# A change to a kernel

A Trainium2 kernel in Tile. Each change is traced through the code before it is run; then its result is given, and at the end why.

## The inputs

From the reference program:

~~~python
D_MODEL = 1024
BATCH = 1
SEQ = 512
DEPTH = 2
GRID_W = 64
CTX_LEN = 256
ROPE_BASE = 10000.0
LN_EPS = 1e-6
RMS_EPS = 1e-6
RET_HEADS = 4
RET_HEAD_DIM = 128
RET_WIDTH = RET_HEADS * RET_HEAD_DIM
RET_CHUNK = 128
MLA_HEADS = 4
MLA_Q_RANK = 384
MLA_KV_RANK = 256
MLA_NOPE = 128
MLA_ROPE = 64
MLA_V = 128
MLA_WIDTH = MLA_HEADS * MLA_V
ATTN_BLOCK = 128
LRU_WIDTH = 512
LRU_BLOCKS = 8
LRU_BLOCK = LRU_WIDTH // LRU_BLOCKS
LRU_C = 8.0
LRU_CONV = 4
SSD_HEADS = 8
SSD_HEAD_DIM = 64
SSD_WIDTH = SSD_HEADS * SSD_HEAD_DIM
SSD_GROUPS = 2
SSD_STATE = 128
SSD_CONV = 4
SSD_CHUNK = 128
SSD_XBC = SSD_WIDTH + 2 * SSD_GROUPS * SSD_STATE
N_BRANCH = 4
BRANCH_WIDTH = 512
D_FF = 2816
FFN_CONV = 3
DEEPNORM_ALPHA = (2 * DEPTH) ** 0.25
DEEPNORM_BETA = (8 * DEPTH) ** -0.25
IN_SPLITS = (N_BRANCH * D_MODEL, RET_WIDTH, RET_WIDTH, RET_WIDTH, RET_WIDTH, MLA_Q_RANK, MLA_KV_RANK, MLA_ROPE, LRU_WIDTH, LRU_WIDTH, SSD_WIDTH, SSD_XBC, 2 * SSD_HEADS)
IN_WIDTH = sum(IN_SPLITS)
~~~

The reference program's inputs, by name, type and shape:

~~~text
x: float32 [1, 512, 1024]
c: float32 [1, 1024]
ctx: float32 [1, 256, 1024]
c_ctx: float32 [1024]
ada_w: float32 [2, 1024, 6144]
ada_b: float32 [2, 6144]
w_in: float32 [2, 1024, 9424]
ret_decay: float32 [2, 2, 4]
ret_gn_w: float32 [2, 512]
ret_gn_b: float32 [2, 512]
mla_q_norm: float32 [2, 384]
mla_w_uq: float32 [2, 384, 768]
mla_kv_norm: float32 [2, 256]
mla_w_ukv: float32 [2, 256, 1024]
lru_conv_w: float32 [2, 4, 512]
lru_conv_b: float32 [2, 512]
lru_gate_w: float32 [2, 2, 2, 8, 64, 64]
lru_gate_b: float32 [2, 2, 2, 512]
lru_lambda: float32 [2, 2, 512]
ssd_conv_w: float32 [2, 4, 1024]
ssd_conv_b: float32 [2, 1024]
ssd_dt_bias: float32 [2, 2, 8]
ssd_a_log: float32 [2, 2, 8]
ssd_d: float32 [2, 8]
ssd_norm_w: float32 [2, 512]
w_branch: float32 [2, 4, 512, 1024]
w_out: float32 [2, 1024, 1024]
ln1_w: float32 [2, 1024]
ln1_b: float32 [2, 1024]
ffn_w_up: float32 [2, 1024, 5632]
ffn_conv_w: float32 [2, 3, 5632]
ffn_conv_b: float32 [2, 5632]
ffn_w_down: float32 [2, 2816, 1024]
ln2_w: float32 [2, 1024]
ln2_b: float32 [2, 1024]
~~~

## The kernel

This version passes the check below. Parts that the changes do not touch are left out, as marked.

~~~python
import numpy as np
import concourse.bass as bass
import concourse.tile as tile
from concourse import mybir
F32 = mybir.dt.float32
F32R = mybir.dt.float32r
AF = mybir.ActivationFunctionType
ALU = mybir.AluOpType
AX = mybir.AxisListType
PSUM = bass.MemoryType.PSUM
DRAM = bass.MemoryType.DRAM
P = 128
D = 1024
DEPTH = 2
SEQ = 512
CTX = 256
T = CTX + SEQ
NT = T // P
D_FF = 2816
NF = D_FF // P
LN_EPS = 1e-6
RMS_EPS = 1e-6
ALPHA = (2 * DEPTH) ** 0.25
RET_SCALE = 128 ** -0.5
MLA_SCALE = 192 ** -0.5
GELU_C = (2.0 / np.pi) ** 0.5
SEG_C = (0, CTX)
SEG_L = (CTX, SEQ)
N_SLOT = 32
N_SLOT_FF = 22
N_HALF = 14
_CO = {}
_n = 0
for _name, _w in (("ident", 128), ("cosr", 256), ("sinr", 256), ("cosm", 128), ("sinm", 128), ("posf", 128), ("posb", 128), ("mu", 128), ("ml", 128), ("rowf", 128), ("rowb", 128), ("col", 2), ("sel", 2)):
    _CO[_name] = (_n, _w)
    _n += _w
NCONST = _n
_PO = {}
# ... lines 39 to 42 left out
NPV = _n
NPR = 48
TCOPT = dict(schedule_with_timeline_sim=False)
def MARK(nc, name):
    pass
def trunk(tc, xin, cc, const, pv, pr, rows, ada_b, ada_w, w_in, w_uq, w_ukv, w_lg, w_br, w_out, w_up, w_dn, out):
    nc = tc.nc
    uid = [0]
    def nm(p):
        uid[0] += 1
        return f"{p}{uid[0]}"
    from contextlib import ExitStack
    with ExitStack() as ctx:
        E = ctx.enter_context
        cp = E(tc.tile_pool(name="cp", bufs=1))
        lp = E(tc.tile_pool(name="lp", bufs=1))
        sm = E(tc.tile_pool(name="sm", bufs=4))
        tp = E(tc.tile_pool(name="tp", bufs=4))
        wp = E(tc.tile_pool(name="wp", bufs=3))
        hp = E(tc.tile_pool(name="hp", bufs=16))
        cur = []
        dp = E(tc.tile_pool(name="dp", bufs=1, space=DRAM))
        pg = E(tc.tile_pool(name="pg", bufs=4, space=PSUM))
        pc = E(tc.tile_pool(name="pc", bufs=4, space=PSUM))
        act, dve, pool, pe, sy = nc.scalar, nc.vector, nc.gpsimd, nc.tensor, nc.sync
        def S(dt=F32, w=T):
            return cur[-1].tile([P, w], dt, tag="q" if w == 512 and len(cur) == 2 else "s", name=nm("s"), **({"bufs": N_HALF} if w == 512 and len(cur) == 2 else {}))
        def G():
            return pg.tile([P, 512], F32, tag="g", name=nm("g"))
        def C():
            return pc.tile([P, 512], F32, tag="c", name=nm("c"))
        def small(n, tag="sm", dt=F32):
            return sm.tile([P, n], dt, tag=tag, name=nm(tag))
        def T256(dt=F32, tag="t"):
            return tp.tile([P, 256], dt, tag=tag, name=nm("t"), bufs=3 if tag == "t" else 4)
        def tt(o, a, b, op):
            dve.tensor_tensor(out=o, in0=a, in1=b, op=op)
        def ts(o, a, s1, op0, s2=None, op1=None):
            if s2 is None:
                dve.tensor_scalar(out=o, in0=a, scalar1=s1, scalar2=None, op0=op0)
            else:
                dve.tensor_scalar(out=o, in0=a, scalar1=s1, scalar2=s2, op0=op0, op1=op1)
        def stt(o, a, s, b, op0, op1):
            dve.scalar_tensor_tensor(out=o, in0=a, scalar=s, in1=b, op0=op0, op1=op1)
        MUL, ADD, SUB, MAX, MIN = ALU.mult, ALU.add, ALU.subtract, ALU.max, ALU.min
        cst = cp.tile([P, NCONST], F32, name="cst")
        sy.dma_start(out=cst, in_=const)
        def K(name):
            o, w = _CO[name]
            return cst[:, o:o + w]
# ... lines 93 to 97 left out
        identr = cp.tile([16, 16], F32R, name="identr")
        act.copy(identr, ident[0:16, 0:16])
        nhalf = cp.tile([P, 16], F32, name="nhalf")
        dve.memset(nhalf, -0.5)
        def rpow(o, a):
            pool.tensor_tensor(out=o, in0=a, in1=nhalf[:, 0:a.shape[-1]], op=ALU.pow)
        def unit(ap, f=1024, shape=None):
            with tc.high_priority(offset=300):
                raw = wp.tile([P, 1024], F32, tag="wr", name=nm("wr"))
                sy.dma_start(out=raw[:, 0:f], in_=ap[:, 0:f])
                hi = wp.tile([P, 1024], F32R, tag="wh", name=nm("wh"))
                act.copy(hi[:, 0:f], raw[:, 0:f])
                lo = wp.tile([P, 1024], F32R, tag="wl", name=nm("wl"))
                tt(lo[:, 0:f], raw[:, 0:f], hi[:, 0:f].bitcast(F32), SUB)
            if shape is None:
                return hi, lo
            a, b = shape
            return (hi[:, 0:f].rearrange("p (a b) -> p a b", a=a), lo[:, 0:f].rearrange("p (a b) -> p a b", a=a))
        def split(src, hi, lo):
            act.copy(hi, src)
            tt(lo, src, hi.bitcast(F32), SUB)
        def mm3(o, sh, sl, mh, ml, start, stop):
            pe.matmul(o, lhsT=sh, rhs=mh, start=start, stop=False)
            pe.matmul(o, lhsT=sh, rhs=ml, start=False, stop=False)
            pe.matmul(o, lhsT=sl, rhs=mh, start=False, stop=stop)
        def fm(wh, wl, nk, x, segs):
            res = []
            for off, n in segs:
                ps = G()
                for k in range(nk):
                    xh, xl = x[k]
                    mm3(ps[:, 0:n], wh[:, k, :], wl[:, k, :], xh[:, off:off + n], xl[:, off:off + n], k == 0, k == nk - 1)
                res.append((ps, off, n))
            return res
# ... lines 132 to 151 left out
        def log1p_of(o, u, n):
            w = S()
            d, r, s, s2, h = (w[:, i * n:(i + 1) * n] for i in range(5))
            ts(d, u, 2.0, ADD)
            dve.reciprocal(r, d)
            tt(s, u, r, MUL)
            tt(s2, s, s, MUL)
            ts(h, s2, 2.0 / 17.0, MUL, 2.0 / 15.0, ADD)
            for k in (13, 11, 9, 7, 5, 3, 1):
                tt(h, h, s2, MUL)
                ts(h, h, 2.0 / k, ADD)
            tt(o, h, s, MUL)
        def exp_negabs(o, x, n):
            stt(o, x, -1.0, x, MUL, MIN)
            act.activation(out=o, in_=o, func=AF.Exp)
        cct = cp.tile([P, 16], F32, name="cct")
# ... lines 168 to 171 left out
        sc = cp.tile([P, 8, 4], F32R, name="sc")
# ... lines 173 to 175 left out
        modc = [cp.tile([P, 4, 2, 8], F32, name=f"modc{l}") for l in range(DEPTH)]
        modr = [dp.tile([2, 2, 2, 512], F32, name=f"modr{l}") for l in range(DEPTH)]
        sel = K("sel")
        MODV = {0: 0, 1: 1, 3: 2, 4: 3}
        def ada_block(l, b):
            r5 = sm.tile([5, 512], F32, tag="row", name=nm("r5"), bufs=2)
# ... lines 182 to 201 left out
            else:
                pe.matmul(p2[0:2, :], lhsT=sel[0:5, :], rhs=r5, start=True, stop=True)
                g2 = sm.tile([2, 512], F32, tag="row", name=nm("g2"), bufs=2)
                act.copy(g2, p2[0:2, :])
                sy.dma_start(out=modr[l][0 if vec == 2 else 1, :, half, :], in_=g2)
        def ada_all(l, blocks):
            for b in blocks:
                ada_block(l, b)
                yield
        def drain(g, n=10 ** 9):
            for _ in range(n):
                if next(g, "end") == "end":
                    return
        def ln_stats(halves, eps=LN_EPS):
            st = sm.tile([P, 2, 6], F32, tag="st", name=nm("st"))
            for i, h in enumerate(halves):
                dve.bn_stats(st[:, i, :], h)
            mv = small(2, "mv")
            dve.bn_aggr(mv, st)
            rs = small(2, "rs")
            ts(rs[:, 0:1], mv[:, 1:2], eps, ADD)
            rpow(rs[:, 1:2], rs[:, 0:1])
            return mv[:, 0:1], rs[:, 1:2]
        def to_hT(l, which, pair, xh, hT):
            strm = 1 if pair == 0 else 0
            t0 = 2 * pair * P
# ... lines 228 to 239 left out
        def new_hT():
            return [(hp.tile([P, T], F32R, tag="h", name=nm("hh")), hp.tile([P, T], F32R, tag="h", name=nm("hl"))) for _ in range(8)]
        def normalise(halves, dst):
            mu, rs = ln_stats(halves)
            for h, d in zip(halves, dst):
                ts(d, h, mu, SUB, rs, MUL)
        def load_gate(l, which, s):
            bc = {}
            for h in range(2):
                bc["g", s, h] = S(w=512)
                sy.dma_start(out=bc["g", s, h], in_=modr[l][which, s, h:h + 1, :].to_broadcast([P, 512]))
            return bc
        def load_bc(l, which):
            bc = load_gate(l, which, 0)
            for i, n in enumerate("wb"):
                for h in range(2):
                    t = S(w=512)
                    sy.dma_start(out=t, in_=rows[l, 2 * which + i:2 * which + i + 1, 512 * h:512 * (h + 1)].to_broadcast([P, 512]))
                    bc[n, h] = t
            return bc
# ... lines 260 to 297 left out
        def conv(ps, dst, wcol, bcol, taps):
            left = (taps - 1) // 2
            for p, off, n in ps:
                act.activation(out=dst[:, off:off + n], in_=p[:, 0:n], func=AF.Identity, bias=bcol, scale=wcol(left))
                for k in range(taps):
                    s = k - left
                    if s == 0:
                        continue
                    a, b = max(0, -s), n - max(0, s)
                    stt(dst[:, off + a:off + b], p[:, a + s:b + s], wcol(k), dst[:, off + a:off + b], MUL, ADD)
        def layer_prep(l):
            q = {}
            v = lp.tile([P, NPV], F32, tag="pv", name=nm("pv"))
            sy.dma_start(out=v, in_=pv[l])
            r = lp.tile([P, NPR], F32, tag="pr", name=nm("pr"))
            sy.dma_start(out=r, in_=pr[l:l + 1, :].to_broadcast([P, NPR]))
            def V(name, a=0, b=None):
                o, w = _PO[name]
                return v[:, o + a:o + (w if b is None else b)]
# ... lines 317 to 324 left out
            lg = lp.tile([P, 8], F32, tag="lgr", name=nm("lgr"))
# ... lines 326 to 329 left out
            l4 = lp.tile([P, 16], F32, tag="l4", name=nm("l4"))
# ... lines 331 to 333 left out
            gb = lp.tile([P, 16], F32, tag="gb", name=nm("gb"))
# ... lines 335 to 337 left out
            gn = lp.tile([P, 8], F32, tag="gn", name=nm("gn"))
# ... lines 339 to 341 left out
            scw = lp.tile([P, 40], F32, tag="scw", name=nm("scw"))
# ... lines 343 to 345 left out
            fcg = lp.tile([P, 88], F32, tag="fcg", name=nm("fcg"))
# ... lines 347 to 350 left out
            a = lp.tile([P, 1, 16], F32, tag="sa", name=nm("sa"))
            act.activation(out=a[:, 0, :], in_=r[:, 24:40], func=AF.Exp)
            ts(a[:, 0, :], a[:, 0, :], -1.0, MUL)
            q["a"] = a
            q["dskip"] = r[:, 40:48]
            return q
        def retention(q, W, hT, full):
            lg = q["lg"]
            dm = S(w=512).rearrange("p (a b) -> p a b", a=4)
            qd = [S(w=512).rearrange("p (a o b) -> p a o b", a=4, o=1) for _ in range(2)]
            kd = lp.tile([P, 8], F32, tag="kd", name=nm("kd"))
            cd = lp.tile([P, 8], F32, tag="cd", name=nm("cd"))
            for h in range(4):
# ... lines 364 to 368 left out
                tt(dm[:, h, :], t[:, 0:P], t[:, P:256], ADD)
                for d, rn in ((0, "rowf"), (1, "rowb")):
                    act.activation(out=qd[d][:, h, 0, :], in_=K(rn), func=AF.Exp, scale=lg[:, 4 * d + h:4 * d + h + 1])
                    act.activation(out=kd[:, 4 * d + h:4 * d + h + 1], in_=K("col")[:, d:d + 1], func=AF.Exp, scale=lg[:, 4 * d + h:4 * d + h + 1])
            ts(kd, kd, RET_SCALE, MUL)
            act.activation(out=cd, in_=lg, func=AF.Exp, scale=128.0)
            outs = []
            toks = list(range(NT))
            qch = toks if full else toks[2:]
            V = q["V"]
            vv = {}
            for h in range(4):
                us = [(unit(W(), shape=(4, 256)), 4) for _ in range(2)]
                ps = tm(us, 256, hT, (1, 2, 0))
                qs, ks = S(), S()
                q3 = qs.rearrange("p (a b) -> p a b", a=6)
# ... lines 385 to 389 left out
                if h % 2 == 0:
                    us = [(unit(W(), shape=(4, 256)), 4) for _ in range(2)]
                    ps = tm(us, 256, hT, (1, 2, 0))
                    for j in range(2):
                        t = S()
# ... lines 395 to 398 left out
                wh, wl = unit(W(), shape=(8, 128))
                gps = fm(wh, wl, 8, hT, [SEG_L] + ([SEG_C] if full else []))
                gs = S()
                for p, off, n in gps:
                    act.activation(out=gs[:, off:off + n], in_=p[:, 0:n], func=AF.Tanh, scale=0.5)
                    stt(gs[:, off:off + n], gs[:, off:off + n], 1.0, p[:, 0:n], ADD, MUL)
                for x3 in (q3, k3):
                    m = S(w=512).rearrange("p (a c b) -> p a c b", a=4, c=2)
                    x4 = x3[:, 2:6, :].rearrange("p a (c b) -> p a c b", c=2)
                    sin1 = sinr[:, :, 0, :]
                    tt(m[:, :, 0, :], x4[:, :, 1, :], sin1, MUL)
                    tt(m[:, :, 1, :], x4[:, :, 0, :], sin1, MUL)
                    tt(x4, x4, cosr.to_broadcast([P, 4, 2, 64]), MUL)
# ... lines 412 to 414 left out
                for src, dst in ((k3, kT), (q3, qT)):
                    for c0, cn in ((2, 4), (0, 2)):
                        if not full and c0 == 0:
                            continue
                        ps = C()
# ... lines 420 to 448 left out
                mv = sm.tile([P, 6, 2], F32, tag="mvr", name=nm("mvr"))
                rs = sm.tile([P, 2, 6], F32, tag="rsr", name=nm("rsr"))
                for c0, cn in ((2, 4),) + (((0, 2),) if full else ()):
# ... lines 452 to 480 left out
                    cs = slice(c0 * P, (c0 + cn) * P)
                    t = S(w=512)
                    act.activation(out=t[:, 0:cn * P], in_=yT[:, 0:cn * P], func=AF.Identity, bias=q["gn"][:, 4 + h:5 + h], scale=q["gn"][:, h:h + 1])
                    tt(gs[:, cs], gs[:, cs], t[:, 0:cn * P], MUL)
                    split(gs[:, cs], oT[0][:, cs], oT[1][:, cs])
                outs.append(oT)
            return outs
        def mla_proj(q, W, hT, full):
            V = q["V"]
            dt = lp.tile([P, 6, 16], F32, tag="dt", name=nm("dt"))
            a = {}
            b = {}
            for p in range(3):
                a[p] = S().rearrange("p (a b) -> p a b", a=2)
                b[p] = S().rearrange("p (a b) -> p a b", a=2)
            qp = (1, 2, 0) if full else (1, 2)
            us = [(unit(W(), shape=(4, 256)), 4) for _ in range(2)]
            ps = tm(us, 256, hT, qp)
            for p in qp:
                act.copy(a[p][:, :, 0:256], ps[p])
            us = [(unit(W(), 832, shape=(4, 208)), 4) for _ in range(2)]
            ps = tm(us, 208, hT, (1, 2, 0))
            for p in (1, 2, 0):
                if p in qp:
# ... lines 505 to 511 left out
            ss = sm.tile([P, 3, 12], F32, tag="ss", name=nm("ss"))
# ... lines 513 to 522 left out
            for p in range(3):
                for t in range(2):
                    i = 2 * p + t
                    if p in qp:
                        ts(a[p][:, t, :], a[p][:, t, :], ss[:, 2, i:i + 1], MUL)
                    ts(b[p][:, t, 0:256], b[p][:, t, 0:256], ss[:, 2, 6 + i:7 + i], MUL)
            lat = {}
            for name, src, nk, ps_, vn in (("kv", b, 2, (1, 2, 0), "kvn"), ("q", a, 3, qp, "qn")):
                for k in range(nk):
                    hi, lo = S(F32R), S(F32R)
                    lat[name, k] = (hi, lo)
                    for grp in ((1, 2), (0,)):
                        if grp[0] not in ps_:
                            continue
                        ps = C()
# ... lines 538 to 546 left out
            for p in (1, 2, 0):
# ... lines 548 to 562 left out
                ps = C()
                for t in range(2):
                    pe.transpose(ps[:, t * P:(t + 1) * P], z[:, t, 64:192], ident)
                    pe.transpose(ps[:, (2 + t) * P:(3 + t) * P], z[:, t, 0:128], ident)
                act.copy(kA[:, 2 * p * P:(2 * p + 2) * P], ps[:, 0:256])
                act.copy(kB[:, 2 * p * P:(2 * p + 2) * P], ps[:, 256:512])
            return lat, (kA, kB), dt
        def mla_core(q, WQ, WK, lat, kr, full):
            outs = []
            qp = (1, 2, 0) if full else (1, 2)
            segs = [SEG_L] + ([SEG_C] if full else [])
            ql = [lat["q", k] for k in range(3)]
            kl = [lat["kv", k] for k in range(2)]
            qn = []
            for u in range(2):
                wh, wl = unit(WQ(u), 768, shape=(6, 128))
                for j in range(2):
                    t = S()
                    for ps, off, n in fm(wh[:, 3 * j:3 * j + 3, :], wl[:, 3 * j:3 * j + 3, :], 3, ql, segs):
                        act.copy(t[:, off:off + n], ps[:, 0:n])
                    qn.append(t)
            us = [(unit(WQ(2), 768, shape=(3, 256)), 3)]
            ps = tm(us, 256, ql, qp)
            qr = [S(), S()]
# ... lines 587 to 612 left out
            wkh, wkl = unit(WK(0), shape=(8, 128))
            wvh, wvl = unit(WK(1), shape=(2, 512))
            vps = {}
            vt = [None] * 4
            kn = [None] * 4
            for h in range(4):
                kn[h] = S()
# ... lines 620 to 622 left out
                    cs = slice(256 * (h // 2), 256 * (h // 2) + 256)
                    vps = tm([((wvh[:, :, cs], wvl[:, :, cs]), 2)], 256, kl, (1, 2, 0))
                    for j in range(2):
                        vt[h + j] = S().rearrange("p (a b) -> p a b", a=6)
                        for p in range(3):
                            act.copy(vt[h + j][:, 2 * p:2 * p + 2, :], vps[p][:, :, j * P:(j + 1) * P])
            for h in range(4):
                k_r = kr[h % 2]
                q_r = qr[h // 2]
                oT = (S(F32R), S(F32R))
                for grp in ((2, 3, 4, 5),) + (((0, 1),) if full else ()):
                    ops = C()
                    for gi, t in enumerate(grp):
# ... lines 636 to 639 left out
                        for i, (off, n) in enumerate(ksegs):
                            ps = G()
                            pe.matmul(ps[:, 0:n], lhsT=qn[h][:, qs], rhs=kn[h][:, off:off + n], start=True, stop=False)
                            pe.matmul(ps[:, 0:n], lhsT=q_r[:, qs], rhs=k_r[:, off:off + n], start=False, stop=True)
                            dve.tensor_reduce(out=mx[:, i:i + 1], in_=ps[:, 0:n], axis=AX.X, op=MAX)
                            sps.append((ps, off, n))
# ... lines 646 to 669 left out
                            pe.matmul(ops[:, gi * P:(gi + 1) * P], lhsT=vt[h][:, j, :], rhs=pT[:, j, :], start=j == 0, stop=j == nk - 1)
                    n = len(grp) * P
                    o = grp[0] * P
                    act.copy(oT[0][:, o:o + n], ops[:, 0:n])
                    tt(oT[1][:, o:o + n], ops[:, 0:n], oT[0][:, o:o + n].bitcast(F32), SUB)
                outs.append(oT)
            return outs
        def lru(q, W, WG, hT, full):
            V = q["V"]
            outs = []
            lo_ = 0 if full else CTX
            osl = slice(lo_, T)
            gm = None
            for f in range(4):
                wh, wl = unit(W(), shape=(8, 128))
                ps = fm(wh, wl, 8, hT, [SEG_C, SEG_L])
                u = S()
                conv(ps, u, lambda k: V("lcw", 4 * k + f, 4 * k + f + 1), V("lcb", f, f + 1), 4)
                wh, wl = unit(W(), shape=(8, 128))
                gps = fm(wh, wl, 8, hT, ([SEG_C] if full else []) + [SEG_L])
                gg, t = S(), S()
                for p, off, n in gps:
                    act.copy(gg[:, off:off + n], p[:, 0:n])
                act.activation(out=t[:, osl], in_=gg[:, osl], func=AF.Square)
                ts(t[:, osl], t[:, osl], 0.044715, MUL, 1.0, ADD)
                tt(t[:, osl], t[:, osl], gg[:, osl], MUL)
                act.activation(out=t[:, osl], in_=t[:, osl], func=AF.Tanh, scale=GELU_C)
                stt(gg[:, osl], t[:, osl], 1.0, gg[:, osl], ADD, MUL)
                if f % 2 == 0:
                    gm = wp.tile([P, 1024], F32, tag="wr", name=nm("wg"))
                    sy.dma_start(out=gm, in_=WG(f // 2))
                g4 = gm.rearrange("p (a b) -> p a b", a=8)
                hh = []
                for d in range(2):
                    t0, t1, a_, = S(), S(), S()
                    for g, dst in ((0, t0), (1, t1)):
                        i = 4 * (f % 2) + 2 * d + g
                        j = 8 * d + 4 * g + f
                        for off, n in (SEG_C, SEG_L):
                            z = C()
                            pe.matmul(z[:, 0:n], lhsT=g4[:, i, :], rhs=u[:, off:off + n], start=True, stop=True)
                            act.activation(out=dst[:, off:off + n], in_=z[:, 0:n], func=AF.Tanh, scale=0.5, bias=q["gb"][:, j:j + 1])
                    c = 4 * d + f
                    nsp, psp = q["l4"][:, c:c + 1], q["l4"][:, 8 + c:9 + c]
                    act.activation(out=a_, in_=t0, func=AF.Exp, scale=nsp, bias=nsp)
                    act.activation(out=t0, in_=t0, func=AF.Tanh, scale=psp, bias=psp)
                    s = S()
                    tt(s, a_, a_, MUL)
                    stt(s, s, 1.0, t0, ADD, MUL)
                    act.activation(out=s, in_=s, func=AF.Sqrt, scale=0.25)
                    stt(t1, t1, 1.0, u, ADD, MUL)
                    tt(s, s, t1, MUL)
                    h_ = S()
                    if d == 0:
                        dve.tensor_tensor_scan(out=h_, data0=a_, data1=s, initial=0.0, op0=MUL, op1=ADD)
                    else:
                        dve.tensor_tensor_scan(out=h_[:, 0:CTX][:, ::-1], data0=a_[:, 0:CTX][:, ::-1], data1=s[:, 0:CTX][:, ::-1], initial=0.0, op0=MUL, op1=ADD)
                        dve.tensor_tensor_scan(out=h_[:, CTX:T][:, ::-1], data0=a_[:, CTX:T][:, ::-1], data1=s[:, CTX:T][:, ::-1], initial=h_[:, 0:1], op0=MUL, op1=ADD)
                    hh.append(h_)
                tt(hh[0][:, osl], hh[0][:, osl], hh[1][:, osl], ADD)
                stt(gg[:, osl], hh[0][:, osl], 0.5, gg[:, osl], MUL, MUL)
                oT = (S(F32R), S(F32R))
                split(gg[:, osl], oT[0][:, osl], oT[1][:, osl])
                outs.append(oT)
            return outs
        def ssd(q, W, hT, dt, full):
            V = q["V"]
            qch = list(range(6)) if full else [2, 3, 4, 5]
            dtt = lp.tile([P, 6, 16, 1], F32, tag="dtt", name=nm("dtt"))
            dt2 = dtt.rearrange("p c x o -> p c (x o)")
            w = S()
            x, e, lgp, dA = (w[:, i * 96:(i + 1) * 96] for i in range(4))
            x3 = x.rearrange("p (c x) -> p c x", c=6)
            tt(x3, dt, q["dtb"].rearrange("p (o x) -> p o x", o=1).to_broadcast([P, 6, 16]), ADD)
            exp_negabs(e, x, 96)
            log1p_of(lgp, e, 96)
# ... lines 746 to 748 left out
            ps = C()[:, 0:96].rearrange("p (c x) -> p c x", c=6)
            pe.matmul(ps[:, :, 0:8], lhsT=K("mu"), rhs=dA3[:, :, 0:8], start=True, stop=True)
            pe.matmul(ps[:, :, 8:16], lhsT=K("ml"), rhs=dA3[:, :, 8:16], start=True, stop=True)
            ac = lp.tile([P, 6, 16], F32, tag="ac", name=nm("ac"))
            dve.tensor_copy(ac, ps)
            ps = C()[:, 0:96].rearrange("p (c x) -> p c x", c=6)
            pe.matmul(ps[:, :, 0:8], lhsT=ident[:, P - 1:P].to_broadcast([P, P]), rhs=ac[:, :, 0:8], start=True, stop=True)
            pe.matmul(ps[:, :, 8:16], lhsT=ident[:, 0:1].to_broadcast([P, P]), rhs=ac[:, :, 8:16], start=True, stop=True)
            cdec = lp.tile([P, 6, 16, 1], F32, tag="cdec", name=nm("cdec"))
            wst = lp.tile([P, 6, 16, 1], F32, tag="wst", name=nm("wst"))
            eac = lp.tile([P, 6, 16, 1], F32, tag="eac", name=nm("eac"))
            w3 = wst.rearrange("p c x o -> p c (x o)")
            tt(w3, ps, ac, SUB)
            act.activation(out=cdec.rearrange("p c x o -> p c (x o)"), in_=ps, func=AF.Exp)
            act.activation(out=w3, in_=w3, func=AF.Exp)
            act.activation(out=eac.rearrange("p c x o -> p c (x o)"), in_=ac, func=AF.Exp)
            tt(w3, w3, dt2, MUL)
            acT = (sm.tile([16, T], F32R, tag="row", name=nm("acTh"), bufs=2), sm.tile([16, T], F32R, tag="row", name=nm("acTl"), bufs=2))
            for c0, cn in ((0, 3), (3, 3)):
                ps = C()
                for c in range(cn):
                    pe.transpose(ps[0:16, c * P:(c + 1) * P], ac[:, c0 + c, :], ident)
                cs = slice(c0 * P, (c0 + cn) * P)
                act.copy(acT[0][:, cs], ps[0:16, 0:cn * P])
                tt(acT[1][:, cs], ps[0:16, 0:cn * P], acT[0][:, cs].bitcast(F32), SUB)
            scw = q["scw"]
            ys = []
            for g in range(2):
                def xbc(i, segs):
                    wh, wl = unit(W(), shape=(8, 128))
                    ps = fm(wh, wl, 8, hT, segs)
                    u, t = S(), S()
                    conv(ps, u, lambda k: scw[:, 8 * k + i:8 * k + i + 1], scw[:, 32 + i:33 + i], 4)
                    sl = slice(segs[0][0], T)
                    act.activation(out=t[:, sl], in_=u[:, sl], func=AF.Tanh)
                    stt(u[:, sl], t[:, sl], 1.0, u[:, sl], ADD, MUL)
                    return u
# ... lines 786 to 795 left out
                for c0, cn in ((2, 4),) + (((0, 2),) if full else ()):
                    ps = C()
                    for c in range(cn):
                        cs = slice((c0 + c) * P, (c0 + c + 1) * P)
                        pe.matmul(ps[:, c * P:(c + 1) * P], lhsT=bT[:, cs], rhs=cT[:, cs], start=True, stop=True)
                    for d, mk in ((0, "mu"), (1, "ml")):
                        tt(cb[d][:, c0:c0 + cn, :], ps[:, 0:cn * P].rearrange("p (a b) -> p a b", a=cn), K(mk).rearrange("p (o b) -> p o b", o=1).to_broadcast([P, cn, P]), MUL)
                xt = [S().rearrange("p (a b) -> p a b", a=3) for _ in range(2)]
                for i in range(2):
                    xT = xbc(2 * g + i, both)
                    for s_ in range(2):
                        ps = C()
                        for c in range(3):
                            pe.transpose(ps[:, c * P:(c + 1) * P], xT[:, (3 * s_ + c) * P:(3 * s_ + c + 1) * P], ident)
                        act.copy(xt[s_][:, :, i * P:(i + 1) * P], ps[:, 0:384].rearrange("p (a b) -> p a b", a=3))
                st = []
                for d, order in ((0, (0, 1, 2, 3, 4, 5)), (1, (1, 0, 5, 4, 3, 2))):
                    sd = [S().rearrange("p (a b) -> p a b", a=3) for _ in range(2)]
                    st.append(sd)
                    h0 = 8 * d + 4 * g
                    for i, c in enumerate(order[:-1]):
                        xw = T256()
                        tt(xw.rearrange("p (h b) -> p h b", h=4), xt[c // 3][:, c % 3, :].rearrange("p (h b) -> p h b", h=4), wst[:, c, h0:h0 + 4, :].to_broadcast([P, 4, 64]), MUL)
                        ps = C()
                        pe.matmul(ps[:, 0:256], lhsT=bt[:, c, :], rhs=xw, start=True, stop=True)
                        nx = order[i + 1]
                        dst = sd[nx // 3][:, nx % 3, :]
                        if i == 0:
                            act.copy(dst, ps[:, 0:256])
                        else:
                            src = sd[c // 3][:, c % 3, :]
                            tt(dst.rearrange("p (h b) -> p h b", h=4), src.rearrange("p (h b) -> p h b", h=4), cdec[:, c, h0:h0 + 4, :].to_broadcast([P, 4, 64]), MUL)
                            tt(dst, dst, ps[:, 0:256], ADD)
                y = [S().rearrange("p (a b) -> p a b", a=3) for _ in range(2)]
                ys.append(y)
                for hl in range(4):
                    h = 4 * g + hl
                    hc = slice(hl * 64, (hl + 1) * 64)
                    xd = S().rearrange("p (d c b) -> p d c b", d=2, c=6)
                    gm = []
                    for d in range(2):
# ... lines 837 to 839 left out
                        L = S()
                        L3 = L.rearrange("p (a b) -> p a b", a=6)
                        for off, n in [SEG_L] + ([SEG_C] if full else []):
                            ps = C()
                            lt = identr[:, col:col + 1].to_broadcast([16, P])
                            pe.matmul(ps[:, 0:n], lhsT=lt, rhs=acT[0][:, off:off + n], start=True, stop=False)
                            pe.matmul(ps[:, 0:n], lhsT=lt, rhs=acT[1][:, off:off + n], start=False, stop=True)
                            for c in range(off // P, (off + n) // P):
                                ts(L3[:, c, :], ps[:, c * P - off:(c + 1) * P - off], ac[:, c, col:col + 1], SUB, 0.0, MIN)
# ... lines 849 to 853 left out
                    for c in qch:
                        pe.matmul(ps[:, c, :], lhsT=gm[0][:, c, :], rhs=xd[:, 0, c, :], start=True, stop=False)
                        pe.matmul(ps[:, c, :], lhsT=gm[1][:, c, :], rhs=xd[:, 1, c, :], start=False, stop=True)
                    for s_ in range(2):
                        c0 = max(3 * s_, qch[0])
                        a_, b_ = c0 - 3 * s_, 3
                        stt(y[s_][:, a_:b_, hc], xt[s_][:, a_:b_, hc], q["dskip"][:, h:h + 1], ps[:, c0:3 * s_ + 3, :], MUL, ADD)
                for c in qch:
                    ps = C()
                    ds = [d for d, z in ((0, 0), (1, 1)) if c != z]
                    for j, d in enumerate(ds):
                        pe.matmul(ps[:, j * 256:(j + 1) * 256], lhsT=cT[:, c * P:(c + 1) * P], rhs=st[d][c // 3][:, c % 3, :], start=True, stop=True)
                    yc = y[c // 3][:, c % 3, :]
                    for j, d in enumerate(ds):
                        h0 = 8 * d + 4 * g
                        t = T256()
                        tt(t.rearrange("p (h b) -> p h b", h=4), ps[:, j * 256:(j + 1) * 256].rearrange("p (h b) -> p h b", h=4), eac[:, c, h0:h0 + 4, :].to_broadcast([P, 4, 64]), MUL)
                        tt(yc, yc, t, ADD)
            ss = sm.tile([P, 4, 6], F32, tag="ssz", name=nm("ssz"))
            qp = (1, 2, 0) if full else (1, 2)
            for g in range(2):
                us = [(unit(W(), shape=(4, 256)), 4) for _ in range(2)]
                zp = tm(us, 256, hT, qp)
                for p in qp:
                    z = S(w=512)
# ... lines 879 to 884 left out
                        tt(yc, yc, z[:, t * 256:(t + 1) * 256], MUL)
                        act.activation(out=z[:, t * 256:(t + 1) * 256], in_=yc, func=AF.Square, accum_out=ss[:, g, c:c + 1])
            c0 = qch[0]
            tt(ss[:, 2, c0:], ss[:, 0, c0:], ss[:, 1, c0:], ADD)
            ts(ss[:, 2, c0:], ss[:, 2, c0:], 1.0 / 512, MUL, 4.0 * RMS_EPS, ADD)
            rpow(ss[:, 3, c0:], ss[:, 2, c0:])
            outs = []
            for g in range(2):
                for c in qch:
                    yc = ys[g][c // 3][:, c % 3, :]
                    ts(yc, yc, ss[:, 3, c:c + 1], MUL)
                for i in range(2):
                    f = 2 * g + i
                    oT = (S(F32R), S(F32R))
                    w = V("snw", f, f + 1)
                    for c0, cn in ((2, 4),) + (((0, 2),) if full else ()):
                        ps = C()
                        for c in range(cn):
                            pe.transpose(ps[:, c * P:(c + 1) * P], ys[g][(c0 + c) // 3][:, (c0 + c) % 3, i * P:(i + 1) * P], ident)
                        cs = slice(c0 * P, (c0 + cn) * P)
                        act.activation(out=oT[0][:, cs], in_=ps[:, 0:cn * P], func=AF.Copy, scale=w)
                        stt(oT[1][:, cs], ps[:, 0:cn * P], w, oT[0][:, cs].bitcast(F32), MUL, SUB)
                    outs.append(oT)
            return outs
        def merge(WG, WB, hT, bo, acc, first, last, full):
            allsl = slice(0 if full else CTX, T)
            segs = [SEG_L] + ([SEG_C] if full else [])
            bw = None
            for f in range(8):
                drain(ada_rest, 1)
                wh, wl = unit(WG(f), shape=(8, 128))
                gp = fm(wh, wl, 8, hT, segs)
                if f % 2 == 0:
                    bw = unit(WB(f // 2), shape=(8, 128))
                o = 4 * (f % 2)
                bp = fm(bw[0][:, o:o + 4, :], bw[1][:, o:o + 4, :], 4, bo, segs)
                t = S()
                for (p, off, n), (b, _, _) in zip(gp, bp):
                    sl = slice(off, off + n)
                    act.activation(out=t[:, sl], in_=p[:, 0:n], func=AF.Tanh, scale=0.5)
                    stt(t[:, sl], t[:, sl], 1.0, b[:, 0:n], ADD, MUL)
                if first:
                    acc.append(dp.tile([P, T], F32, name=nm("acc")))
                else:
                    r = S()
                    sy.dma_start(out=r[:, allsl], in_=acc[f][:, allsl])
                    tt(t[:, allsl], t[:, allsl], r[:, allsl], ADD)
                if last:
                    hi, lo = S(F32R), S(F32R)
                    act.activation(out=hi[:, allsl], in_=t[:, allsl], func=AF.Copy, scale=0.5)
                    stt(lo[:, allsl], t[:, allsl], 0.5, hi[:, allsl].bitcast(F32), MUL, SUB)
                    acc[f] = (hi, lo)
                else:
                    sy.dma_start(out=acc[f][:, allsl], in_=t[:, allsl])
        def phase(n):
            cur[:] = [None] * (n - 1) + [None]
            cm = tc.tile_pool(name=nm("ph"), bufs=(N_SLOT, N_SLOT_FF)[n - 1], reuse_waits="tile")
            cur[-1] = cm.__enter__()
            return cm
        ph = phase(1)
        res = [xin[t * P:(t + 1) * P, :] for t in range(NT)]
        prep = layer_prep(0)
        xin_sb = {}
        hT = new_hT()
        def first_pair(pair):
            xs = []
            for a in range(2):
                hs = []
                for h in range(2):
                    t = S(w=512)
                    sy.dma_start(out=t, in_=res[2 * pair + a][:, 512 * h:512 * (h + 1)])
                    hs.append(t)
                normalise(hs, hs)
                xs.append(hs)
            return xs
        first = {p: first_pair(p) for p in range(3)}
# ... lines 961 to 963 left out
        from itertools import chain
        ada_rest = chain(ada_all(0, (4, 5, 8, 9, 6, 7, 10, 11)), ada_all(1, (2, 3, 0, 1, 4, 5, 8, 9, 6, 7, 10, 11)))
        for l in range(DEPTH):
            full = l < DEPTH - 1
            pairs = (1, 2, 0) if full else (1, 2)
            wi = [0]
            def W():
                wi[0] += 1
                return w_in[l, wi[0] - 1]
            def WGate(b):
                return lambda f: w_in[l, 42 + 8 * b + f]
            def WBr(b):
                return lambda u: w_br[l, b, u]
            acc = []
            MARK(nc, f"ret{l}")
            ro = retention(prep, W, hT, full)
            MARK(nc, f"mlaproj{l}")
            lat, kr, dt = mla_proj(prep, W, hT, full)
            MARK(nc, f"merge0{l}")
            merge(WGate(0), WBr(0), hT, ro, acc, True, False, full)
            MARK(nc, f"mlacore{l}")
            mo = mla_core(prep, lambda u: w_uq[l, u], lambda u: w_ukv[l, u], lat, kr, full)
            MARK(nc, f"ssd{l}")
            so = ssd(prep, W, hT, dt, full)
            MARK(nc, f"merge1{l}")
            merge(WGate(1), WBr(1), hT, mo, acc, False, False, full)
            MARK(nc, f"lru{l}")
            lo_ = lru(prep, W, lambda u: w_lg[l, u], hT, full)
            MARK(nc, f"merge3{l}")
            merge(WGate(3), WBr(3), hT, so, acc, False, False, full)
            MARK(nc, f"merge2{l}")
            merge(WGate(2), WBr(2), hT, lo_, acc, False, True, full)
            MARK(nc, f"wout{l}")
            sl = slice(0 if full else CTX, T)
            aT = acc
            bc = load_bc(l, 0)
            hT2 = new_hT()
            mid = [None] * NT
            for p in pairs:
                if p == 0:
                    bc.update(load_gate(l, 0, 1))
                for a in range(2):
                    mid[2 * p + a] = dp.tile([P, D], F32, name=nm("mid"))
                ps = tm_wide(lambda k: unit(w_out[l, k]), 8, lambda k: [(aT[k][0][:, (2 * p + a) * P:(2 * p + a + 1) * P], aT[k][1][:, (2 * p + a) * P:(2 * p + a + 1) * P]) for a in range(2)])
                to_hT(l, 1, p, post_norm(p, ps, res, bc, mid, True), hT2)
            MARK(nc, f"up{l}")
            ph.__exit__(None, None, None)
            ph = phase(2)
            V = prep["V"]
# ... lines 1013 to 1036 left out
            for p in pairs:
                if p == 0:
                    bc.update(load_gate(l, 1, 1))
                for a in range(2):
                    t = 2 * p + a
                    new[t] = dp.tile([P, D], F32, name=nm("new")) if full else out[(t - 2) * P:(t - 1) * P, :]
                def xsl(k):
                    with tc.high_priority(offset=300):
                        hi, lo = T256(F32R, "v"), T256(F32R, "v")
                        split(sv[k][:, 2 * p * P:(2 * p + 2) * P], hi, lo)
                    return [(hi[:, a * P:(a + 1) * P], lo[:, a * P:(a + 1) * P]) for a in range(2)]
# ... lines 1048 to 1060 left out
    def put(name, a):
        o, w = _CO[name]
        c[:a.shape[0], o:o + w] = a
# ... lines 1064 to 1082 left out
def _pack(inputs):
    a = {k: np.asarray(v) for k, v in inputs.items()}
    L = DEPTH
    r = {}
    def kt(w, cols):
        w = w[:, cols]
        return w.reshape(w.shape[0] // P, P, -1).transpose(1, 0, 2)
    def fl(x):
        return np.ascontiguousarray(x).reshape(P, -1)
    def pad(x):
        o = np.zeros((P, 1024), np.float32)
        o[:, :x.shape[1]] = x
        return o
# ... lines 1096 to 1100 left out
    def col(x):
        return np.moveaxis(x.reshape(*x.shape[:-1], -1, P), -1, 0).reshape(P, -1)
# ... lines 1103 to 1106 left out
        pvs.append(np.concatenate([col(g[n]) for n in ("ret_gn_w", "ret_gn_b", "mla_q_norm", "mla_kv_norm", "lru_conv_w", "lru_conv_b", "lru_gate_b", "lru_lambda", "ssd_conv_w", "ssd_conv_b", "ssd_norm_w")] + [col(fcw), col(g["ffn_conv_b"])], 1))
# ... lines 1108 to 1110 left out
        def fmu(c0):
            us.append(fl(kt(wi, ar(c0, c0 + P))))
        def tmu(cols):
            m = kt(wi, cols)
            for u in range(2):
                us.append(pad(fl(m[:, 4 * u:4 * u + 4])))
# ... lines 1117 to 1160 left out
_ORDER = ["xin", "cc", "const", "pv", "pr", "rows", "ada_b", "ada_w", "w_in", "w_uq", "w_ukv", "w_lg", "w_br", "w_out", "w_up", "w_dn"]
def kernel(**inputs):
# ... lines 1163 to 1167 left out
    for name in _ORDER:
        x = np.ascontiguousarray(packed[name])
        arrays[f"in_{name}_dram"] = x
        args.append(nc.dram_tensor(f"in_{name}_dram", x.shape, mybir.dt.from_np(x.dtype), kind="ExternalInput").ap())
    args.append(nc.dram_tensor("out_0_dram", (SEQ, D), F32, kind="ExternalOutput").ap())
# ... lines 1173 to 1177 left out
~~~

## The check

Each version is built for the chip and then run in the instruction-level simulator with its race detector on. The run must end, and the outputs must be finite and agree with the reference within bounds. A version can fail by a data race, a semaphore race, a deadlock, NaN or inf, wrong values, a read of memory that it has not written, or a refusal by the build. The simulator fills memory that was never written with NaN and refuses most reads of bytes that still belong to an earlier tile. Tile gives a tile its slot at its first write; tiles of one tag take their slots in the order in which the code first writes them, while other ready work may be reordered; a deadlock over slots is found when the kernel is built. The race detector takes semaphore waits and drains, with what follows from them, as order. Queue order serves between TensorE's matmuls and transposes, except in the row-tile case below; on another engine it does not order a compute instruction's write after an earlier compute instruction's read, whatever the distance. It also counts as data races, when nothing orders them, two engines on one PSUM bank and 32-partition quadrant, reads included; two matmuls from different row tiles of one tiling mode into one bank and quadrant; and two Pool instructions in which different Q7 cores both read or both write the same 16 partitions, the cores being counted from each operand's start partition. A wait on an engine's compute instruction covers its earlier compute instructions. Most reads of SBUF or PSUM bytes last written under another tensor's name are refused, padding included.

## Change 1, to the kernel above

~~~diff
--- before.py
+++ after.py
@@ -27,6 +27,8 @@
 SEG_C = (0, CTX)
 SEG_L = (CTX, SEQ)
 N_SLOT = 32
+F_RET, F_MLAP, F_MLAU, F_MLAC = 0, 40, 40, 0
+F_SSD0, F_SSDS, F_SSDH, F_SSDI, F_LRU = 0, 10, 10, 10, 10
 N_SLOT_FF = 22
 N_HALF = 14
 _CO = {}
@@ -354,7 +356,7 @@
             q["a"] = a
             q["dskip"] = r[:, 40:48]
             return q
-        def retention(q, W, hT, full):
+        def retention(q, W, hT, full, outs):
             lg = q["lg"]
             dm = S(w=512).rearrange("p (a b) -> p a b", a=4)
             qd = [S(w=512).rearrange("p (a o b) -> p a o b", a=4, o=1) for _ in range(2)]
@@ -372,7 +374,6 @@
                     act.activation(out=kd[:, 4 * d + h:4 * d + h + 1], in_=K("col")[:, d:d + 1], func=AF.Exp, scale=lg[:, 4 * d + h:4 * d + h + 1])
             ts(kd, kd, RET_SCALE, MUL)
             act.activation(out=cd, in_=lg, func=AF.Exp, scale=128.0)
-            outs = []
             toks = list(range(NT))
             qch = toks if full else toks[2:]
             V = q["V"]
@@ -402,6 +403,7 @@
                 for p, off, n in gps:
                     act.activation(out=gs[:, off:off + n], in_=p[:, 0:n], func=AF.Tanh, scale=0.5)
                     stt(gs[:, off:off + n], gs[:, off:off + n], 1.0, p[:, 0:n], ADD, MUL)
+                yield 0
                 for x3 in (q3, k3):
                     m = S(w=512).rearrange("p (a c b) -> p a c b", a=4, c=2)
                     x4 = x3[:, 2:6, :].rearrange("p a (c b) -> p a c b", c=2)
@@ -484,10 +486,9 @@
                     tt(gs[:, cs], gs[:, cs], t[:, 0:cn * P], MUL)
                     split(gs[:, cs], oT[0][:, cs], oT[1][:, cs])
                 outs.append(oT)
-            return outs
-        def mla_proj(q, W, hT, full):
+                yield F_RET
+        def mla_proj(q, W, hT, full, lat, kr, dt):
             V = q["V"]
-            dt = lp.tile([P, 6, 16], F32, tag="dt", name=nm("dt"))
             a = {}
             b = {}
             for p in range(3):
@@ -526,7 +527,7 @@
                     if p in qp:
                         ts(a[p][:, t, :], a[p][:, t, :], ss[:, 2, i:i + 1], MUL)
                     ts(b[p][:, t, 0:256], b[p][:, t, 0:256], ss[:, 2, 6 + i:7 + i], MUL)
-            lat = {}
+            yield F_MLAP
             for name, src, nk, ps_, vn in (("kv", b, 2, (1, 2, 0), "kvn"), ("q", a, 3, qp, "qn")):
                 for k in range(nk):
                     hi, lo = S(F32R), S(F32R)
@@ -566,9 +567,9 @@
                     pe.transpose(ps[:, (2 + t) * P:(3 + t) * P], z[:, t, 0:128], ident)
                 act.copy(kA[:, 2 * p * P:(2 * p + 2) * P], ps[:, 0:256])
                 act.copy(kB[:, 2 * p * P:(2 * p + 2) * P], ps[:, 256:512])
-            return lat, (kA, kB), dt
-        def mla_core(q, WQ, WK, lat, kr, full):
-            outs = []
+            kr += [kA, kB]
+            yield F_MLAP
+        def mla_core(q, WQ, WK, lat, kr, full, outs):
             qp = (1, 2, 0) if full else (1, 2)
             segs = [SEG_L] + ([SEG_C] if full else [])
             ql = [lat["q", k] for k in range(3)]
@@ -626,6 +627,7 @@
                         vt[h + j] = S().rearrange("p (a b) -> p a b", a=6)
                         for p in range(3):
                             act.copy(vt[h + j][:, 2 * p:2 * p + 2, :], vps[p][:, :, j * P:(j + 1) * P])
+            yield F_MLAU
             for h in range(4):
                 k_r = kr[h % 2]
                 q_r = qr[h // 2]
@@ -673,10 +675,9 @@
                     act.copy(oT[0][:, o:o + n], ops[:, 0:n])
                     tt(oT[1][:, o:o + n], ops[:, 0:n], oT[0][:, o:o + n].bitcast(F32), SUB)
                 outs.append(oT)
-            return outs
-        def lru(q, W, WG, hT, full):
+                yield F_MLAC
+        def lru(q, W, WG, hT, full, outs):
             V = q["V"]
-            outs = []
             lo_ = 0 if full else CTX
             osl = slice(lo_, T)
             gm = None
@@ -695,6 +696,7 @@
                 tt(t[:, osl], t[:, osl], gg[:, osl], MUL)
                 act.activation(out=t[:, osl], in_=t[:, osl], func=AF.Tanh, scale=GELU_C)
                 stt(gg[:, osl], t[:, osl], 1.0, gg[:, osl], ADD, MUL)
+                yield 0
                 if f % 2 == 0:
                     gm = wp.tile([P, 1024], F32, tag="wr", name=nm("wg"))
                     sy.dma_start(out=gm, in_=WG(f // 2))
@@ -726,13 +728,13 @@
                         dve.tensor_tensor_scan(out=h_[:, 0:CTX][:, ::-1], data0=a_[:, 0:CTX][:, ::-1], data1=s[:, 0:CTX][:, ::-1], initial=0.0, op0=MUL, op1=ADD)
                         dve.tensor_tensor_scan(out=h_[:, CTX:T][:, ::-1], data0=a_[:, CTX:T][:, ::-1], data1=s[:, CTX:T][:, ::-1], initial=h_[:, 0:1], op0=MUL, op1=ADD)
                     hh.append(h_)
+                    yield F_LRU
                 tt(hh[0][:, osl], hh[0][:, osl], hh[1][:, osl], ADD)
                 stt(gg[:, osl], hh[0][:, osl], 0.5, gg[:, osl], MUL, MUL)
                 oT = (S(F32R), S(F32R))
                 split(gg[:, osl], oT[0][:, osl], oT[1][:, osl])
                 outs.append(oT)
-            return outs
-        def ssd(q, W, hT, dt, full):
+        def ssd(q, W, hT, dt, full, outs):
             V = q["V"]
             qch = list(range(6)) if full else [2, 3, 4, 5]
             dtt = lp.tile([P, 6, 16, 1], F32, tag="dtt", name=nm("dtt"))
@@ -763,7 +765,7 @@
             act.activation(out=w3, in_=w3, func=AF.Exp)
             act.activation(out=eac.rearrange("p c x o -> p c (x o)"), in_=ac, func=AF.Exp)
             tt(w3, w3, dt2, MUL)
-            acT = (sm.tile([16, T], F32R, tag="row", name=nm("acTh"), bufs=2), sm.tile([16, T], F32R, tag="row", name=nm("acTl"), bufs=2))
+            acT = (S(F32R)[0:16, :], S(F32R)[0:16, :])
             for c0, cn in ((0, 3), (3, 3)):
                 ps = C()
                 for c in range(cn):
@@ -808,6 +810,7 @@
                         for c in range(3):
                             pe.transpose(ps[:, c * P:(c + 1) * P], xT[:, (3 * s_ + c) * P:(3 * s_ + c + 1) * P], ident)
                         act.copy(xt[s_][:, :, i * P:(i + 1) * P], ps[:, 0:384].rearrange("p (a b) -> p a b", a=3))
+                yield F_SSD0
                 st = []
                 for d, order in ((0, (0, 1, 2, 3, 4, 5)), (1, (1, 0, 5, 4, 3, 2))):
                     sd = [S().rearrange("p (a b) -> p a b", a=3) for _ in range(2)]
@@ -826,6 +829,7 @@
                             src = sd[c // 3][:, c % 3, :]
                             tt(dst.rearrange("p (h b) -> p h b", h=4), src.rearrange("p (h b) -> p h b", h=4), cdec[:, c, h0:h0 + 4, :].to_broadcast([P, 4, 64]), MUL)
                             tt(dst, dst, ps[:, 0:256], ADD)
+                yield F_SSDS
                 y = [S().rearrange("p (a b) -> p a b", a=3) for _ in range(2)]
                 ys.append(y)
                 for hl in range(4):
@@ -858,6 +862,7 @@
                         c0 = max(3 * s_, qch[0])
                         a_, b_ = c0 - 3 * s_, 3
                         stt(y[s_][:, a_:b_, hc], xt[s_][:, a_:b_, hc], q["dskip"][:, h:h + 1], ps[:, c0:3 * s_ + 3, :], MUL, ADD)
+                    yield F_SSDH
                 for c in qch:
                     ps = C()
                     ds = [d for d, z in ((0, 0), (1, 1)) if c != z]
@@ -869,6 +874,7 @@
                         t = T256()
                         tt(t.rearrange("p (h b) -> p h b", h=4), ps[:, j * 256:(j + 1) * 256].rearrange("p (h b) -> p h b", h=4), eac[:, c, h0:h0 + 4, :].to_broadcast([P, 4, 64]), MUL)
                         tt(yc, yc, t, ADD)
+                yield F_SSDI
             ss = sm.tile([P, 4, 6], F32, tag="ssz", name=nm("ssz"))
             qp = (1, 2, 0) if full else (1, 2)
             for g in range(2):
@@ -888,7 +894,6 @@
             tt(ss[:, 2, c0:], ss[:, 0, c0:], ss[:, 1, c0:], ADD)
             ts(ss[:, 2, c0:], ss[:, 2, c0:], 1.0 / 512, MUL, 4.0 * RMS_EPS, ADD)
             rpow(ss[:, 3, c0:], ss[:, 2, c0:])
-            outs = []
             for g in range(2):
                 for c in qch:
                     yc = ys[g][c // 3][:, c % 3, :]
@@ -905,13 +910,12 @@
                         act.activation(out=oT[0][:, cs], in_=ps[:, 0:cn * P], func=AF.Copy, scale=w)
                         stt(oT[1][:, cs], ps[:, 0:cn * P], w, oT[0][:, cs].bitcast(F32), MUL, SUB)
                     outs.append(oT)
-            return outs
+                yield 0
         def merge(WG, WB, hT, bo, acc, first, last, full):
             allsl = slice(0 if full else CTX, T)
             segs = [SEG_L] + ([SEG_C] if full else [])
             bw = None
             for f in range(8):
-                drain(ada_rest, 1)
                 wh, wl = unit(WG(f), shape=(8, 128))
                 gp = fm(wh, wl, 8, hT, segs)
                 if f % 2 == 0:
@@ -936,6 +940,7 @@
                     acc[f] = (hi, lo)
                 else:
                     sy.dma_start(out=acc[f][:, allsl], in_=t[:, allsl])
+                yield (11.7 if full else 7.8) + (3.5 if next(ada_rest, 1) is None else 0)
         def phase(n):
             cur[:] = [None] * (n - 1) + [None]
             cm = tc.tile_pool(name=nm("ph"), bufs=(N_SLOT, N_SLOT_FF)[n - 1], reuse_waits="tile")
@@ -975,24 +980,39 @@
             def WBr(b):
                 return lambda u: w_br[l, b, u]
             acc = []
+            credit = [0.0]
+            fill = []
+            def weave(gen, last=False):
+                for c in gen:
+                    credit[0] += c
+                    while fill and credit[0] > 0:
+                        d = next(fill[0], None)
+                        if d is None:
+                            fill.pop(0)
+                        else:
+                            credit[0] -= d
+                    if not fill:
+                        credit[0] = min(credit[0], 0.0)
+            def queue(b, o, first=False, last=False):
+                fill.append(merge(WGate(b), WBr(b), hT, o, acc, first, last, full))
+            ro, mo, so, lo_, lat, kr = [], [], [], [], {}, []
+            dt = lp.tile([P, 6, 16], F32, tag="dt", name=nm("dt"))
             MARK(nc, f"ret{l}")
-            ro = retention(prep, W, hT, full)
+            weave(retention(prep, W, hT, full, ro))
+            queue(0, ro, first=True)
             MARK(nc, f"mlaproj{l}")
-            lat, kr, dt = mla_proj(prep, W, hT, full)
-            MARK(nc, f"merge0{l}")
-            merge(WGate(0), WBr(0), hT, ro, acc, True, False, full)
+            weave(mla_proj(prep, W, hT, full, lat, kr, dt))
             MARK(nc, f"mlacore{l}")
-            mo = mla_core(prep, lambda u: w_uq[l, u], lambda u: w_ukv[l, u], lat, kr, full)
+            weave(mla_core(prep, lambda u: w_uq[l, u], lambda u: w_ukv[l, u], lat, kr, full, mo))
+            queue(1, mo)
             MARK(nc, f"ssd{l}")
-            so = ssd(prep, W, hT, dt, full)
-            MARK(nc, f"merge1{l}")
-            merge(WGate(1), WBr(1), hT, mo, acc, False, False, full)
+            weave(ssd(prep, W, hT, dt, full, so))
+            queue(3, so)
             MARK(nc, f"lru{l}")
-            lo_ = lru(prep, W, lambda u: w_lg[l, u], hT, full)
-            MARK(nc, f"merge3{l}")
-            merge(WGate(3), WBr(3), hT, so, acc, False, False, full)
-            MARK(nc, f"merge2{l}")
-            merge(WGate(2), WBr(2), hT, lo_, acc, False, True, full)
+            weave(lru(prep, W, lambda u: w_lg[l, u], hT, full, lo_))
+            queue(2, lo_, last=True)
+            MARK(nc, f"rest{l}")
+            weave(iter([1e9]))
             MARK(nc, f"wout{l}")
             sl = slice(0 if full else CTX, T)
             aT = acc
~~~

### Trace

1. The diff, hunk by hunk.
- Constants: nine `F_*` credit numbers.
- `retention`, `mla_core`, `lru`, `ssd`: become generators filling a passed `outs`.
- `mla_proj`: fills the passed `lat`, `kr`; `dt` (pool `lp`, tag "dt") is now made by the layer loop.
- `ssd`: `acT` moves from `sm` tag "row" (2 slots) to two `S(F32R)` tiles, tag "s", rows 0:16.
- `merge`: becomes a generator; the ada block moves from the start of a step to its yield.
- Layer loop: `weave` runs merge steps at the yields; `queue` appends merges. Shared tags are "s" (32), "wr"/"wh"/"wl" (3 each), PSUM "g" and "c" (4 each) and "row" (2).

2. Python names. `kr += [kA, kB]` acts on a parameter, so it extends the caller's list in place. `lat[name, k] = (hi, lo)` fills the caller's dict. `mla_core` and `ssd` are generators whose bodies start only when `weave` iterates them, after `mla_proj` has been exhausted. `ro` is queued after retention has filled it, `mo`, `so` and `lo_` likewise. No name is read before it is filled.

3. Weight order. `W()` counts through `wi[0]`. Only retention, mla_proj, ssd and lru call it, and those still run in that order, each to its end. Merges use `WGate` with the fixed index `42 + 8 * b + f`, so weaving cannot shift a weight.

4. Layer 0 credit, by hand. A step costs 11.7, or 15.2 with an ada block. Retention yields only zeros with `fill` empty. First mla_proj yield: 40, 24.8, 9.6, -5.6, so merge0 f=0,1,2. Second: 34.4, 19.2, 4.0, -11.2, so f=3,4,5. `F_MLAU`: 28.8, 13.6, -1.6, so f=6,7. The ssd yields add 120, giving 118.4; seven merge1 steps take 106.4 and the remaining 12 runs f=7, ending at -3.2. In lru the spent merge1 is popped at 6.8 and merge3 begins. The final `iter([1e9])` empties the list, so `acc` holds eight (hi, lo) pairs before `aT = acc`.

5. Order of the partial sums. Could merge1 read `acc[f]` before merge0 wrote it? Only `fill[0]` is advanced and it is popped only when exhausted, so f=7 of merge0 precedes f=0 of merge1 in code. Both go through the same DRAM tile, whose write and read Tile orders. The order of branches stays 0, 1, 3, 2.

6. Ada blocks. `ada_all` yields None after each block, so `next(ada_rest, 1) is None` holds for 8 + 12 = 20 calls and then gives 1. Layer 0 has 32 merge steps, so all twenty are traced before `load_bc(0, 0)` reads `modr`. No printed line inside the woven branches reads `modc` or `modr`. The body of `ada_block` is partly left out.

7. Tag "row". Would `r5` and `g2` of an ada block starve while `acT` lives through ssd? With `acT` still there both slots would be held. The new line `acT = (S(F32R)[0:16, :], S(F32R)[0:16, :])` takes them away, leaving two slots for `r5` and `g2`.

8. `acT` contents. The loop over `(0, 3), (3, 3)` writes columns 0:384 and 384:768 of rows 0:16 in both tiles; the matmul reads `acT[0][:, off:off + n]` within those, with `identr` also 16 rows from partition 0. F32R tiles already live in tag "s". Rows 16:128 are never read, so no NaN enters.

9. "s" slots in mla_proj and mla_core, layer 0. At the first yield: `ro` 8, `a` and `b` 6, `t` 1: 15. At the second: `ro` 8, `lat` 10, `kr` 2, `t` 1: 21. In mla_core `ro` is now still live: 8 + 10 + 2 + `qn` 4 = 24. After `tm(us, 256, ql, qp)` the six q latents die. Before `F_MLAU`: `ro` 8, kv latents 4, `kr` 2, `qn` 4, `qr` 2, `kn` 4, `vt` 4 = 28. The omitted qr lines start from about 20, leaving about 12 for temporaries; their exact number is not printed. From the head loop on `ro` is dead by step 4, so that loop gains nothing.

10. "s" slots in ssd. `mo` was live there before too; the addition is `acT`. Second group, inside a head: `mo` 8, `acT` 2, first `y` 2, `cT` 1, `cb` 2, `xt` 2, `st` 4, `y` 2, `xd` 1, `gm` (the two `L`) 2 = 26, with one or two more if omitted lines hold a temporary. At `yield F_SSDH` the head tiles are dead: 23 + `t` + `r` = 25. At the end: `ys` 4, `so` 8, `z`, and at most `mo` 8. All stay under 32.

11. "s" slots in lru and the tail. At f=3: `so` 8, outs 6, `u`, `gg`, two `hh`, plus `t` and `r`: 20 at a yield, about 22 inside a direction. Last merge: `lo_` 8, `acc` up to 16, `t`, `r`: 26.

12. Weight slots across yields. `bw` is held from an even f to the next odd f, now with main units in between. Main branches hold at most two units, `us` of two or `wkh` with `wvh`, so "wh" and "wl" reach 2 + 1 = 3 of 3. Only one merge is in progress, so no second `bw` exists. `gm` holds one "wr" through two lru rounds while merge raws pass through the other two; each raw dies at its split. Slots come from a free pool, so a long holder does not block the others in rotation. The new `yield 0` in lru precedes the `gm` load.

13. PSUM. Could a bank be held over a yield? Retention reads `gps` before `yield 0`; lru copies `p` to `gg`; mla_proj's `a` and `b` are in SBUF; `vps` is copied to `vt` before `F_MLAU`; the hl loop's `stt` reads `ps` before `F_SSDH`. A full merge step takes 2 + 2 "g" banks, as before. No main-branch bank is pinned.

14. Layer 1. `fill` and `credit` are fresh. Steps cost 7.8: 40 gives six, then 33.2 gives f=6,7, the pop empties `fill` and credit is clipped to 0. `dt` reuses the single "dt" slot at its first write in mla_proj, after layer 0's readers. In layer 1 `a[0]` is unwritten and gets no slot.

15. Weighing. The riskiest new access is the allocation of "wh" and "wl" by the main branch while `bw` is held over a yield; the count of 3 of 3 closes it, as `yield` never falls where the main branch itself holds a unit. Next comes `ro` overlapping mla_core at 28 of 32, with some unprinted temporaries. Nothing found fails, so the forecast is that the version builds and agrees with the reference; the residual risk is a slot deadlock in omitted lines.

Verdict before the run: it passes the check (chance of passing: 84 in 100).

### Result

The version passed the check.

## Why change 1 passed

A near version deadlocked:

~~~text
DeadlockException: Deadlock detected!
Tile pv2854_16506 (needed by I-16507, InstDMACopy from kernel.py::313) is waiting for a slot of tag 'pv' of pool 'lp' (bufs=1); all of that tag's slots are held by pv3_102.
Tile pr2855_16508 (needed by I-16509, InstDMACopy from kernel.py::315) is waiting for a slot of tag 'pr' of pool 'lp' (bufs=1); all of that tag's slots are held by pr4_104.
Tile r51040_5936 (needed by I-5937, InstDMACopy from kernel.py::184) is waiting for a slot of tag 'row' of pool 'sm' (bufs=2); all of that tag's slots are held by acTh959_5444, acTl960_5445.
[cut]
~~~

From that version to this one:

~~~diff
--- before.py
+++ after.py
@@ -766,5 +766,5 @@
             act.activation(out=eac.rearrange("p c x o -> p c (x o)"), in_=ac, func=AF.Exp)
             tt(w3, w3, dt2, MUL)
-            acT = (sm.tile([16, T], F32R, tag="row", name=nm("acTh"), bufs=2), sm.tile([16, T], F32R, tag="row", name=nm("acTl"), bufs=2))
+            acT = (S(F32R)[0:16, :], S(F32R)[0:16, :])
             for c0, cn in ((0, 3), (3, 3)):
                 ps = C()
~~~

The riskiest place is tag "row" of pool `sm`, which has two slots. `r5` and `g2` of `ada_block` use it, and in the near version both `acT` tiles did too.

`acT` is written early in `ssd` and last read in the head loop of the second group. Before the change no ada block was traced in that span, because `drain(ada_rest, 1)` ran only in merges outside `ssd`. Weaving puts ada blocks inside it. At the first `yield F_SSDS` credit goes from -1.6 to 8.4, so one merge1 step runs and `next(ada_rest, 1)` traces a block.

The near version's message says so: `r51040_5936` waits for tag 'row', "all of that tag's slots are held by acTh959_5444, acTl960_5445". Those slots come free only after head matmuls that the code writes later. What holds those matmuls back is not named in the cut message; likely it is tiles of a shared tag that must be first written after the stalled block's, such as `p2`. The `pv` and `pr` lines concern the next layer and are likely knock-on.

`acT = (S(F32R)[0:16, :], S(F32R)[0:16, :])` leaves "row" to the ada blocks. The two tiles go to tag "s", where the count in a second-group head is 26 of 32, with some of those tiles made in left-out lines. The message shows both slots held by the `acT` tiles, and the code still has reads of those tiles to come at that point.

On a chip. No chip run of this version is shown, and a pass in the simulator leaves that open.

The trace in hindsight. The forecast was right. Step 7 decided it: it asked whether `r5` and `g2` would starve and closed that with the new `acT` line. Steps 8 and 10 checked the contents and the "s" count at the new place. 

Step 15 ranked "wh" and "wl" as the riskiest, while the near version's run shows "row" to be the place that broke. Its 28 of 32 is the count before `F_MLAU`; no printed line reads the four kv latents after that yield, so the merge step woven there, with its `t`, counts 25.

Steps 6, 9, 10, 13 and 14 rested partly on left-out lines of `ada_block`, `mla_proj`, `mla_core` and `ssd`. The pass settles their doubts about slots for this build.

To carry over. When work is woven into a branch, list each pool tag that the woven work takes and check that the tiles which the branch holds from before the yield to a read after it leave free as many of that tag's slots as the woven work holds at once.
